# A change to a kernel

A Trainium2 kernel in Tile for eight cores. Each change is traced through the code before it is run; then its result is given, and at the end why.

## The inputs

From the reference program:

~~~python
D_MODEL = 1024
BATCH = 1
SEQ = 256
DEPTH = 2
CTX_LEN = 256
GRID_W = 64
ATTN_WIDTH = D_MODEL // 2
RWKV_WIDTH = D_MODEL - ATTN_WIDTH
ATTN_QK_DIM = 64
ATTN_V_DIM = 2 * ATTN_QK_DIM
ATTN_HEADS = ATTN_WIDTH // ATTN_V_DIM
ROPE_THETA = 10000.0
Q_BLOCK = 128
SUBLN_EPS = 1e-5
RWKV_HEAD = 64
RWKV_HEADS = RWKV_WIDTH // RWKV_HEAD
DECAY_LORA = 32
AAA_LORA = 32
MV_LORA = 32
GATE_LORA = 96
LNX_EPS = 64e-5
IN_SIZES = (ATTN_WIDTH, ATTN_WIDTH, ATTN_WIDTH,
            RWKV_WIDTH, RWKV_WIDTH, RWKV_WIDTH,
            2 * DECAY_LORA, 2 * AAA_LORA, GATE_LORA)
N_IN = sum(IN_SIZES)
D_FF = 2816
N_EXPERTS = 8
TOP_K = 2
D_FF_EXPERT = 3584
NORM_EPS = 1e-6
kernel_name = "hybrid_diffattn_rwkv7_moe_dit"
~~~

The reference program's inputs, by name, type and shape, before any split over the cores:

~~~text
x: bfloat16 [1, 256, 1024]
c: bfloat16 [1, 1024]
ctx: bfloat16 [1, 256, 1024]
c_ctx: bfloat16 [1024]
ada_w: bfloat16 [2, 1024, 6144]
ada_b: bfloat16 [2, 6144]
norm1_g: bfloat16 [2, 1024]
norm2_g: bfloat16 [2, 1024]
w_in: bfloat16 [2, 1024, 3296]
w_out: bfloat16 [2, 1024, 1024]
diff_lambda: bfloat16 [2, 4, 64]
subln_g: bfloat16 [2, 128]
rwkv_mu: bfloat16 [2, 3, 2, 512]
rwkv_w0: bfloat16 [2, 2, 512]
rwkv_w2: bfloat16 [2, 2, 32, 512]
rwkv_a0: bfloat16 [2, 2, 512]
rwkv_a2: bfloat16 [2, 2, 32, 512]
rwkv_v0: bfloat16 [1, 512]
rwkv_v1: bfloat16 [1, 512, 32]
rwkv_v2: bfloat16 [1, 32, 512]
rwkv_g2: bfloat16 [2, 96, 512]
rwkv_k_k: bfloat16 [2, 512]
rwkv_k_a: bfloat16 [2, 512]
rwkv_r_k: bfloat16 [2, 512]
lnx_w: bfloat16 [2, 512]
lnx_b: bfloat16 [2, 512]
ffn_w1: bfloat16 [1, 1024, 2816]
ffn_w3: bfloat16 [1, 1024, 2816]
ffn_w2: bfloat16 [1, 2816, 1024]
router_w: bfloat16 [1, 1024, 8]
exp_w1: bfloat16 [1, 8, 1024, 3584]
exp_w3: bfloat16 [1, 8, 1024, 3584]
exp_w2: bfloat16 [1, 8, 3584, 1024]
final_g: bfloat16 [1024]
~~~

## The kernel

This version passes the check below. Parts that the changes do not touch are left out, as marked.

~~~python
import contextlib
import math
import ml_dtypes
import numpy as np
import concourse.bass as bass
from concourse import mybir
BF = mybir.dt.bfloat16
HF = mybir.dt.float16
F32 = mybir.dt.float32
F32R = mybir.dt.float32r
I32 = mybir.dt.int32
A = mybir.AluOpType
F = mybir.ActivationFunctionType
AX = mybir.AxisListType
GROUPS = [list(range(8))]
KAPPA = -math.exp(-0.5)
HEADS8 = ("core_a", "core_b", "hbm")
def input_shard_spec():
    s = HEADS8
    return {
        "rwkv_w0": (None, None, s),
        "rwkv_w2": (None, None, None, s),
        "rwkv_a0": (None, None, s),
        "rwkv_a2": (None, None, None, s),
        "rwkv_v0": (None, s),
        "rwkv_v2": (None, None, s),
        "rwkv_g2": (None, None, s),
        "rwkv_k_k": (None, s),
        "rwkv_k_a": (None, s),
        "rwkv_r_k": (None, s),
        "lnx_w": (None, s),
        "lnx_b": (None, s),
        "ffn_w1": (None, None, s),
        "ffn_w3": (None, None, s),
        "ffn_w2": (None, s, None),
        "exp_w1": (None, s, None, None),
        "exp_w3": (None, s, None, None),
        "exp_w2": (None, s, None, None),
    }
def _tables():
    p = np.arange(128)
    P, Q = np.meshgrid(p, p, indexing="ij")
    chunk = (P // 64) == (Q // 64)
    blk = (P // 16) == (Q // 16)
    lt, le, gt, ge = P < Q, P <= Q, P > Q, P >= Q
    mfull = np.stack([np.stack([lt & chunk, le & chunk]), np.stack([gt & chunk, ge & chunk])])
    m16t = np.stack([lt & blk, gt & blk])
    m16 = np.stack([gt & blk, lt & blk])
    ml = np.stack([gt & chunk & ~blk, lt & chunk & ~blk])
    ident = np.eye(128)
    cen = np.concatenate([ident, ident - ((P // 64) == (Q // 64)) / 64.0], axis=1)
    rot = np.zeros((128, 128))
    for b in range(0, 128, 32):
# ... lines 54 to 56 left out
    tri = (P < Q).astype(float)
    iota = np.broadcast_to(np.arange(256), (128, 256))
    cols = [
        mfull.transpose(2, 0, 1, 3).reshape(128, 512),
# ... lines 61 to 64 left out
        tri,
        iota,
        cen,
    ]
    bft = np.concatenate([c.astype(np.float32) for c in cols], axis=1)
    inv = 10000.0 ** (-np.arange(0, 32, 2, dtype=np.float32) / 32)
    t = np.arange(256)
# ... lines 72 to 75 left out
    f32t = np.concatenate([np.tile(cos, (2, 1)), np.tile(sin, (2, 1))], axis=1)
    return bft.astype(ml_dtypes.bfloat16), f32t.astype(np.float32), ident.astype(ml_dtypes.bfloat16)
def kernel(tc, ins, outs):
    Kernel(tc, ins, outs).run()
class Kernel:
    def __init__(self, tc, ins, outs):
        self.tc, self.nc, self.ins, self.out = tc, tc.nc, ins, outs[0]
        self.n = 0
        self.stack = contextlib.ExitStack()
        self.tanhs, self.lnset, self.lnlast = [], None, None
    def T(self, pool, shape, dt, tag, bufs=None):
        self.n += 1
        key = (getattr(pool, "name", id(pool)), tag)
        kw = {} if bufs is None else {"bufs": bufs}
        return pool.tile(list(shape), dt, name=f"{tag}_{self.n}", tag=tag, **kw)
    def PS(self, tag, shape=(128, 512), dt=F32, bufs=None):
        bufs = {"n0": 3, "n1": 3}.get(tag, bufs)
        return self.T(self.psum, shape, dt, tag, bufs)
    def exchange(self, pairs, **kw):
        tc = self.tc
        with tc.collective(replica_groups=GROUPS, shared_outs=[o for o, _ in pairs], sems=len(pairs)) as cc:
            incs = [cc.remote_dma_broadcast_einops(o, i, remote_sem=s, **kw) for s, (o, i) in zip(cc.sems, pairs)]
            for s, inc, (o, _) in zip(cc.sems, incs, pairs):
                cc.wait_inc(s, inc, acquire=[o])
    def gather(self, *pairs):
        self.exchange(pairs, repeat="R p f -> S p R f")
    def a2a(self, *pairs):
        self.exchange(pairs, rearrange="R P S F -> S P R F")
    def warm(self, n, after, tag="pj"):
        ps = self.PS(tag)
        for j in range(n):
            i = self.nc.tensor.matmul(ps[:], lhsT=self.onesb[:], rhs=self.mfull, start=j == 0, stop=j == n - 1)
            if j == 0:
                self.nosync(i, *after)
    def nosync(self, later, *earlier):
        for e in earlier:
            if e is not None:
                self.after(later, e, sync=False)
    def logexp(self):
        i = self.nc.scalar.preload_act_table_set("natural_log_exp_and_others")
        self.nosync(i, *self.tanhs)
        self.tanhs = []
        self.lnset = i
    def tanh(self, out, in_, **kw):
        i = self.nc.scalar.activation(out=out, in_=in_, func=F.Tanh, **kw)
        self.tanhs.append(i)
        if self.lnlast is not None:
            self.nosync(i, self.lnlast)
        return i
    def rsqrt(self, out, in_, scale, eps):
        bias = 0.0 if eps is None else self.eps[eps][: out.shape[0], :]
        i = self.nc.scalar.activation(out=out, in_=in_, func=F.Ln, scale=scale, bias=bias)
        self.nosync(i, self.lnset)
        self.lnlast = self.nc.scalar.activation(out=out, in_=out, func=F.Exp, scale=-0.5)
    def run(self):
        tc = self.tc
        with tc.sbuf_pool(name="per", bufs=1) as per:
            self.per = per
            pscm = tc.psum_pool(name="ps", bufs=2)
            self.psum = pscm.__enter__()
            with tc.sbuf_pool(name="ffn", bufs=1) as self.ffnp:
                with tc.sbuf_pool(name="l0", bufs=1) as self.wp:
                    adap = tc.sbuf_pool(name="adap", bufs=1, side="right")
                    self.adap = adap.__enter__()
                    with tc.sbuf_pool(name="emb", bufs=1) as self.emb:
                        self.setup()
                    def between():
                        self.own_tokens()
                        yield
                        yield from self.setup2()
                        adap.__exit__(None, None, None)
                        self.wl1 = self.enter(tc.sbuf_pool(name="wl1", bufs=1, side="right"))
                        self.layer1_tiles()
                    with tc.sbuf_pool(name="o0", bufs=1) as op:
                        with tc.sbuf_pool(name="m0", bufs=1) as pool:
                            self.mixer(0, pool, op, between)
                        self.mixer_out(0, op)
                self.ewp = self.enter(tc.sbuf_pool(name="ewp", bufs=1, side="right"))
                self.layer0()
            with tc.sbuf_pool(name="o1", bufs=1) as op:
                with tc.sbuf_pool(name="m1", bufs=1, reuse_waits="tile") as pool:
                    H1 = self.norm_gather(pool, 1, 0, 64, "h1")
                    self.h = lambda k, s: H1[k // 4][:, :, k % 4, 32 * s : 32 * s + 32]
                    self.hall = lambda k: H1[k // 4][:, :, k % 4, :].rearrange("p r (s t) -> p s r t", s=2)
                    self.mixer(1, pool, op)
                with tc.sbuf_pool(name="moe", bufs=1, reuse_waits="tile") as self.mp:
                    self.moe_buffers()
                    self.mixer_out(1, op)
                    H3 = self.norm_gather(self.mp, 1, 1, 32, "h3")
                    pscm.__exit__(None, None, None)
                    with tc.psum_pool(name="mps", bufs=1, reuse_waits="tile") as self.psum:
                        self.moe(H3)
                    with tc.psum_pool(name="fps", bufs=1, reuse_waits="tile") as self.psum:
                        self.combine()
            self.stack.close()
    def enter(self, cm):
        return self.stack.enter_context(cm)
    def load(self, out, in_, after=None):
        i = self.nc.sync.dma_start(out=out, in_=in_)
        if after is not None:
            self.after(i, after)
        return i
    def after(self, later, earlier, sync=True):
        cls = mybir.DependencyClass.Sync if sync else mybir.DependencyClass.NoSync
        info = mybir.DependencyInfo(cls, mybir.DependencyReason.DATA)
        self.tc.add_manual_dep(later.ins, earlier.ins.name, info, reason="paced load")
    def setup(self):
        nc, ins, per, wp = self.nc, self.ins, self.per, self.wp
        T = self.T
# ... lines 185 to 191 left out
        idt = T(per, [128, 128], BF, "idt")
        self.idb = idt[:]
        raA = T(self.emb, [32, 128], BF, "raA")
        raB = T(self.emb, [38, 128], BF, "raB")
# ... lines 196 to 222 left out
        idf = T(per, [128, 128], F32, "idf")
        idh = T(per, [128, 128], HF, "idh")
        id2 = T(per, [128, 64], F32, "id2")
        w0 = T(per, [1, 2, 128], BF, "w0row")
# ... lines 227 to 229 left out
        for e in (1e-6, 1e-5, 64e-5):
            t = T(per, [128, 1], F32, f"eps{len(self.eps)}")
            v.memset(t[:], e)
            self.eps[e] = t
        v.memset(onesb[:], 1.0)
        v.tensor_copy(out=onesr[:], in_=onesb[:])
        v.tensor_copy(out=idh[:], in_=idt[:])
        v.tensor_copy(out=idf[:], in_=idt[:])
        for d in range(2):
            v.tensor_copy(out=id2[64 * d : 64 * d + 64, :], in_=idt[64 * d : 64 * d + 64, 64 * d : 64 * d + 64])
        self.onesr, self.onesb, self.idf, self.idh, self.id2 = onesr, onesb, idf[:], idh, id2[:]
        pc = T(per, [128, 166], F32, "pc")
        pa = self.PS("n0", (128, 32), BF)
# ... lines 243 to 248 left out
        th = T(per, [128, 2, 8], F32, "cth")
# ... lines 250 to 257 left out
        M = T(per, [128, 2, 6, 8, 2], F32, "M")
# ... lines 259 to 285 left out
        self.rotm, self.trim, self.iota = cb[:, 1280:1408], cb[:, 1408:1536], cb[:, 1536:1792]
# ... lines 287 to 316 left out
        nc.scalar.copy(out=ph[0:64, :], in_=pb[:, 0:19])
        nc.scalar.copy(out=ph[64:128, :], in_=pb[:, 0:19])
# ... lines 319 to 338 left out
    def diags(self, l, pool):
        nc, T, der, ph = self.nc, self.T, self.der, self.ph
        for j in (1, 2, 0):
            t = T(pool, [128, 3, 128], HF, f"mixd{l}{j}")
            c = 6 * l + 2 * j
            for i, co in enumerate((der[:, 3 * l + j : 3 * l + j + 1], ph[:, c : c + 1], ph[:, c + 1 : c + 2])):
                x = (nc.gpsimd if l else nc.vector).tensor_scalar(out=t[:, i, :], in0=self.idh[:], scalar1=co, scalar2=None, op0=A.mult)
                if l:
                    self.nosync(x, self.bhlast)
            self.mixd[l, j] = t
    def setup2(self):
        nc, ins, per, wp, T = self.nc, self.ins, self.per, self.wp, self.T
# ... lines 351 to 359 left out
        self.after(red, self.hlast, sync=False)
# ... lines 361 to 385 left out
        tp = self.PS("pj", (128, 512), BF)
        for q in range(4):
            nc.tensor.transpose(tp[:, q * 128 : q * 128 + 128], wvr[:, q * 128 : q * 128 + 128], self.idb)
        nc.scalar.copy(out=wvt[:].rearrange("p q n -> p (q n)"), in_=tp[:])
# ... lines 390 to 392 left out
        nc.scalar.copy(out=pay2[:, 20:68].bitcast(HF), in_=ep[:, 0:96])
# ... lines 394 to 415 left out
    def layer1_tiles(self):
        self.win.append(self.T(self.wl1, [128, 8, 800], BF, "win1"))
        self.wo.append(self.T(self.wl1, [128, 8, 1024], BF, "wo1"))
    def load_layer1(self, gate):
        self.load_win(self.wl1, 1, gate, gate, self.win[1])[1]()
    def load_wout1(self, gate):
        self.load(self.wo[1][:], self.ins["w_out"][1].rearrange("(k p) n -> p k n", p=128), gate)
    def expert_prefetch(self):
        self.ew = [self.ins[f"exp_w{i}"][0, 0] for i in (1, 3, 2)]
        self.wt = [self.T(self.ewp, [128, 4096], BF, f"ew{j}") for j in range(8)]
    def chunk_loads(self, lo, hi, gate):
        for j in range(lo, hi):
            self.chunk_load(j, j, gate)
    def moe_buffers(self):
        self.wt += [self.T(self.mp, [128, 4096], BF, f"ew{j}") for j in range(8, 12)]
    def chunk(self, j, slot):
        w = self.wt[slot][:]
        return w.rearrange("p (k n) -> p k n", k=4 if j % 3 == 2 else 8)
    def chunk_load(self, j, slot, gate=None):
        f, w = divmod(j, 3)
        src = self.ew[w]
        src = src[f * 512 : f * 512 + 512, :] if w == 2 else src[:, f * 512 : f * 512 + 512]
        self.load(self.chunk(j, slot), src.rearrange("(k p) n -> p k n", p=128), gate)
    def coef(self, l, which):
        nc = self.nc
        M, g = self.M, (self.g1, self.g2)[which]
        a = self.T(self.per, [128, 8, 2], F32, f"coef{l}{which}")
        nc.vector.tensor_scalar(out=a[:], in0=M[:, l, 3 * which + 1], scalar1=1.0, scalar2=None, op0=A.add)
        i = nc.vector.tensor_tensor(out=a[:], in0=a[:], in1=g[:, 8 * l : 8 * l + 8].unsqueeze(2).to_broadcast([128, 8, 2]), op=A.mult)
        self.AB[l, which] = (a, M[:, l, 3 * which])
        return i
    def modmm(self, sc, ada, t0, nt, dst):
        nc = self.nc
        ps = self.PS("pj")
        for j in range(nt):
            for k in range(8):
                nc.tensor.matmul(ps[:, 4 * j : 4 * j + 4], lhsT=ada[:, k, (t0 + j) * 128 : (t0 + j + 1) * 128], rhs=sc[:, k, :], start=k == 0, stop=k == 7)
        st = self.T(self.per, [128, 12, 4], F32, "mst", 2)
        nc.vector.tensor_copy(out=st[:, 0:nt, :].rearrange("p t c -> p (t c)"), in_=ps[:, 0 : 4 * nt])
        return nc.vector.tensor_tensor(out=dst.rearrange("p (t s) -> p t s", s=2), in0=st[:, 0:nt, 0:2], in1=st[:, 0:nt, 2:4], op=A.add)
    def load_win(self, pool, l, a1=None, a2=None, w=None):
        W = self.ins["w_in"][l].rearrange("(k p) n -> p k n", p=128)
        pid, half = self.pid, self.half
        w = w or self.T(pool, [128, 8, 800], BF, f"win{l}")
        G = W[:, :, 0:3072].rearrange("p k (g n) -> p k g n", n=512)
        self.load(w[:, :, 448:672], W[:, :, 3072:3296], a1)
        for dst, g in ((256, 4), (384, 5), (128, 3), (0, 0), (64, 1)):
            self.load(w[:, :, dst : dst + 64], G[:, :, g, bass.ds(pid * 64, 64)], a1 if g == 4 else a2)
        self.load(w[:, :, 672:800], W[:, :, bass.ds(half * 128 + 1024, 128)], a2)
        def rest():
            self.nc.gpsimd.tensor_copy(out=w[:, :, 320:384], in_=w[:, :, 256:320])
            self.nc.gpsimd.tensor_copy(out=w[:, :, 192:256], in_=w[:, :, 128:192])
        return w, rest
    def load_head_small(self, l):
        nc, ins, per, T = self.nc, self.ins, self.per, self.T
# ... lines 471 to 496 left out
        nc, wp, T = self.nc, self.wp, self.T
# ... lines 498 to 536 left out
    def own_tokens(self):
        nc, T, pid = self.nc, self.T, self.pid
        xown = self.xown
        X = T(self.per, [128, 8, 64], F32, "X")
        tp = self.PS("pj", (128, 8, 64), BF)
        for k in range(8):
            nc.tensor.transpose(tp[:, k, :], xown[:, k * 128 : k * 128 + 128], self.idb[0:64, 0:64])
        nc.scalar.copy(out=X[:], in_=tp[:])
        self.X = X
    def proj(self, l, c0, m, lo=0, halves=False, tag="pj"):
        nc = self.nc
        ps = self.PS(tag)
# ... lines 549 to 558 left out
    def proj2(self, l, c0):
        ps = self.PS("pj")
        w = self.win[l]
        for k in range(8):
            self.nc.tensor.matmul(ps[:], lhsT=w[:, k, c0 : c0 + 128], rhs=self.hall(k), start=k == 0, stop=k == 7)
            if k == 3:
                yield
        return ps
    def attn_proj(self, l, st):
        nc, wk, T = self.nc, self.sk, self.T
        v = nc.vector
        ps = yield from self.proj2(l, 0)
        if l == 0:
            nc.scalar.copy(out=st["qT"][:, 0:256], in_=ps[0:64, 0:256])
        nc.scalar.copy(out=st["kT"][:, 0:256], in_=ps[64:128, 0:256])
        qk = T(wk, [128, 256], HF, "qk")
        nc.scalar.copy(out=qk[:], in_=ps[:, 256:512])
# ... lines 576 to 586 left out
        nc.scalar.copy(out=vT[:], in_=vp[:])
        yield
        tp = self.PS("pj", (128, 512), HF)
        for i in range(4):
            nc.tensor.transpose(tp[:, i * 128 : i * 128 + 128], vT[:, i * 128 : i * 128 + 128], self.idh)
        nc.scalar.copy(out=st["V"][:], in_=tp[:])
        yield
    def attn(self, l, st, s, snd):
        nc, wk, T = self.nc, self.sk, self.T
# ... lines 596 to 623 left out
    def mix(self, pool, ps, l, j, lo=0, hi=512, tag="pj"):
        nc = self.nc
        x = self.T(pool, [128, 512], HF, "mx")
        nc.scalar.copy(out=x[:, lo:hi], in_=ps[:, lo:hi])
        o = self.PS(tag)
        d = self.mixd[l, j]
        nc.tensor.matmul(o[:, lo:hi], lhsT=d[:, 0, :], rhs=x[:, lo:hi], start=True, stop=False)
        for c in range(lo, hi, 256):
            nc.tensor.matmul(o[:, c + 1 : c + 256], lhsT=d[:, 1, :], rhs=x[:, c : c + 255], start=False, stop=False)
            nc.tensor.matmul(o[:, c : c + 255], lhsT=d[:, 2, :], rhs=x[:, c + 1 : c + 256], start=False, stop=c + 256 >= hi)
        return o
    def sigmoid(self, out, in_, bias=0.0):
        act = self.nc.scalar.activation
        i = act(out=out, in_=in_, func=F.Exp, scale=-1.0, bias=bias)
        self.nosync(i, self.lnset)
        act(out=out, in_=out, func=F.Ln, bias=1.0)
        self.lnlast = act(out=out, in_=out, func=F.Exp, scale=-1.0)
    def rwkv_prep(self, l, R):
        nc, wk, T = self.nc, self.wk, self.T
        v, ph, der = nc.vector, self.ph, self.der
        g = nc.gpsimd
        def W(tag, dt=F32, rows=128, n=512):
            return T(wk if tag in keep else self.pk, [rows, n], dt, tag, 1)
        keep = {"bT", "kT_", "bh", "kh", "ah", "kd", "At", "Rr", "e2"}
        mm = nc.tensor.matmul
# ... lines 649 to 694 left out
        self.lnlast = nc.scalar.activation(out=e2[:], in_=E[:], func=F.Exp, scale=KAPPA)
        PC = T(wk, [128, 8], F32, "PC")
# ... lines 697 to 710 left out
        nc.scalar.copy(out=ah[:], in_=At[:])
# ... lines 712 to 720 left out
    def rwkv_prep2(self, l, R):
        nc, wk, T, sk = self.nc, self.wk, self.T, self.sk
        v, g, ph, der = nc.vector, nc.gpsimd, self.ph, self.der
        mm = nc.tensor.matmul
# ... lines 725 to 754 left out
        VC = R["Vt"]
        tp = self.PS("pj")
        for i in range(2):
            mm(tp[:, i * 256 : i * 256 + 256], lhsT=vb[:, i * 128 : i * 128 + 128], rhs=self.cen, start=True, stop=True)
        nc.scalar.copy(out=VC[:].rearrange("p i c s k -> p (i c s k)"), in_=tp[:])
# ... lines 760 to 764 left out
        nc.scalar.copy(out=r[:, lo_:], in_=r2[:, lo_:])
# ... lines 766 to 774 left out
    def rwkv_seg(self, l, s, need_y, R):
        nc, wk, T = self.nc, self.sk, self.T
        v = nc.vector
        mm = nc.tensor.matmul
        AA = (R["At"], R["Rr"])
        tok = lambda i: slice(256 * s + 128 * i, 256 * s + 128 * i + 128)
        tag = f"n{s}"
        NB = lambda: self.PS(tag)
        na = 2 if need_y else 1
        hs = [slice(0, 64), slice(64, 128)]
        def inter(lhs, rhs, n):
            out = []
            for d in range(2):
                b = NB()
                for i in range(2):
                    mm(b[:, 256 * i : 256 * i + n], lhsT=lhs(hs[d], i), rhs=rhs(hs[d], i), start=True, stop=True)
                out.append(b[:].rearrange("p (i a t) -> p i a t", i=2, a=2))
            return out
        DT = T(wk, [128, 2, 2, 128], HF, "DT", 2)
# ... lines 794 to 801 left out
        def cross(a):
            out = []
            for d in range(2):
                b = NB()
                for j in range(2):
                    for i in range(2):
                        mm(b[:, 256 * j + 128 * i : 256 * j + 128 * i + 128], lhsT=key[j][hs[d], tok(i)], rhs=AA[a][hs[d], tok(i)], start=True, stop=True)
                out.append(b[:].rearrange("p (j i t) -> p j i t", j=2, i=2))
            return out
# ... lines 811 to 813 left out
        Y = T(wk, [128, 4, 128], HF, "Y1", 3)
# ... lines 815 to 825 left out
        def level(lev, Y, Pc, Pt):
# ... lines 827 to 829 left out
            NP = T(wk, [128, 4, 128], HF, "NP", 3)
            nc.scalar.copy(out=cat(NP), in_=ps[:])
            NT = None
            if lev < 2:
# ... lines 834 to 836 left out
                NT = T(wk, [128, 4, 128], HF, "NT", 3)
# ... lines 838 to 841 left out
            Z = T(wk, [128, 4, 128], HF, "Y1", 3)
# ... lines 843 to 848 left out
        tp = self.PS(tag, (128, 2, 384), HF)
# ... lines 850 to 853 left out
        BK = T(wk, [128, 2, 2, 128], HF, "BK", 2)
        nc.scalar.copy(out=Rt[:, :, :, 0, :].rearrange("p d i k -> p i d k"), in_=tp[:, :, 0:128].rearrange("p i (d k) -> p i d k", d=2))
        nc.scalar.copy(out=BK[:].rearrange("p i b k -> p i (b k)"), in_=tp[:, :, 128:384])
# ... lines 857 to 864 left out
        nc.scalar.copy(out=Rt[:, :, :, 1, :], in_=av[:, 0:256].rearrange("p (d i k) -> p d i k", d=2, i=2))
# ... lines 866 to 869 left out
        ps = NB()
# ... lines 871 to 874 left out
        M = T(wk, [128, 4, 128], HF, "Mm", 2)
        nc.scalar.copy(out=cat(M), in_=ps[:])
        ps = NB()
# ... lines 878 to 881 left out
        def step(x, add):
            ps = NB()
            if add is not None:
                mm(ps[:], lhsT=self.idh[:], rhs=cat(add), start=True, stop=False)
            for j in range(4):
                mm(ps[:, j * 128 : j * 128 + 128], lhsT=M[:, j, :], rhs=x[:, j, :], start=add is None, stop=add is None or j == 3)
            return ps
# ... lines 889 to 896 left out
        Z = T(wk, [128, 4, 128], HF, "NT", 3)
        nc.scalar.copy(out=cat(Z), in_=step(R2, None)[:])
        yield
        ps = step(Z, R2)
        WU = T(wk, [128, 2, 2, 2, 64], HF, "WU", 2)
        pw = ps[:].rearrange("p (d i a k) -> p d i a k", d=2, i=2, a=2)
        nc.scalar.copy(out=WU[:, 0].rearrange("p i d k -> p d i k"), in_=pw[:, :, :, 0, :])
# ... lines 904 to 917 left out
        base = 4 * s
# ... lines 919 to 948 left out
        nc.scalar.copy(out=Sc[0:64, b, :], in_=S[0:64, b, :])
        nc.vector.tensor_copy(out=Sc[64:128, b, :], in_=S[64:128, b, :][:, ::-1, :])
    def rwkv_out(self, l, R, snd):
        nc, wk, T = self.nc, self.sk, self.T
        v, g = nc.vector, nc.gpsimd
        mm = nc.tensor.matmul
# ... lines 955 to 957 left out
        gp = self.PS("n1")
        V = R["V"]
# ... lines 960 to 975 left out
        nc.scalar.copy(out=rk[:], in_=gp[:, 256 : 256 + n])
        ga = T(wk, [128, n, 64], F32, "yga")
        nc.scalar.copy(out=ga[:].rearrange("p q k -> p (q k)"), in_=gp[:, 0 : 64 * n])
        pre = T(wk, [128, n, 64], F32, "ypre")
        for s in segs:
# ... lines 981 to 988 left out
        yc = T(wk, [128, n, 64], F32, "yc")
        nc.scalar.activation(out=sq[:], in_=y3, func=F.Square)
        v.tensor_tensor(out=yc[:], in0=y3, in1=ga[:], op=A.mult)
        v.tensor_reduce(out=vs[:], in_=sq[:], axis=AX.X, op=A.add)
        self.rsqrt(vs[:], vs[:], 1.0 / 64, 64e-5)
        v.tensor_tensor(out=yc[:], in0=yc[:], in1=bc(vs[:]), op=A.mult)
# ... lines 995 to 998 left out
        tp = self.PS("n0", (128, 256), HF)
        for i in range(2):
            nc.tensor.transpose(tp[:, i * 128 : i * 128 + 128], ob[:, i].rearrange("p s k -> p (s k)"), self.idh)
        nc.scalar.copy(out=snd[:], in_=tp[:].rearrange("p (r t) -> p r t", t=32))
    def mixer(self, l, pool, op, between=None):
        nc, T, tc = self.nc, self.T, self.tc
# ... lines 1005 to 1009 left out
        R = {}
        with tc.sbuf_pool(name=f"pk{l}", bufs=1, reuse_waits="tile") as self.pk:
            self.rwkv_prep(l, R)
        def attn_all():
            yield from self.attn_proj(l, st)
            for s in range(l, 2):
                yield from self.attn(l, st, s, sa)
            self.a2a((ra[:], sa[:]))
            yield from self.wout_attn(l, op, ra, na)
        def seg(s):
            yield from self.rwkv_seg(l, s, s >= l, R)
            if s == 0:
                yield from self.rwkv_chain(0, 0, R)
        with tc.sbuf_pool(name=f"sk{l}", bufs=1, reuse_waits="tile") as self.sk:
            gens = [(0, seg(0)), (0, seg(1)), (0, self.rwkv_prep2(l, R)), (2, attn_all())]
            if between is not None:
                gens.append((6, between()))
            n = 0
            while gens:
                for x in list(gens):
                    if x[0] <= n and next(x[1], gens) is gens:
                        gens.remove(x)
                n += 1
# ... lines 1033 to 1035 left out
    def mixer_out(self, l, op):
        na = 64 if l == 0 else 32
        rr = self.T(op, [128, 8, 32], HF, "rrc")
        self.a2a((rr[:], self.sr[:]))
        self.wout_rwkv(l, op, rr, na)
    def wout_attn(self, l, pool, ra, na):
        nc, T = self.nc, self.T
# ... lines 1043 to 1046 left out
        sq = T(pool, [128, 4, na], BF, "osq")
        nc.scalar.activation(out=sq[:], in_=oT[:], func=F.Square)
        yield
        st = self.PS("pj")
# ... lines 1051 to 1056 left out
        ps = self.PS("pj")
# ... lines 1058 to 1061 left out
        for hf in range(2):
            self.resid(pool, l, 2, ps[:, 4 * na * hf : 4 * na * hf + 4 * na], na, hf)
    def wout_rwkv(self, l, pool, rr, na):
        nc, T = self.nc, self.T
# ... lines 1066 to 1072 left out
        if l:
            self.chunk_load(8, 8, x)
        w = self.wo[l]
        for hf in range(2):
# ... lines 1077 to 1081 left out
    def seg_bc(self, t, na, hf):
        t = t[:, 4 * hf : 4 * hf + 4, :]
        if na == 64:
            return t.unsqueeze(3).to_broadcast([128, 4, 2, 32])
        return t[:, :, 1:2].to_broadcast([128, 4, 32])
    def xview(self, t, na):
        if na == 64:
            return t.rearrange("p k (s t) -> p k s t", s=2)
        return t
    def xhalf(self, na, hf):
        return self.X[:, 4 * hf : 4 * hf + 4, 64 - na : 64]
    def resid(self, pool, l, typ, ps, na, hf):
        nc = self.nc
        t = self.T(pool, [128, 4, na], F32, "rsd", 2)
        X = self.xhalf(na, hf)
        psv = ps.rearrange("p (k t) -> p k t", k=4)
        nc.vector.tensor_tensor(out=self.xview(t[:], na), in0=self.xview(psv, na), in1=self.seg_bc(self.M[:, l, typ], na, hf), op=A.mult)
        nc.vector.tensor_tensor(out=X, in0=X, in1=t[:], op=A.add)
    def norm(self, pool, na, a, b, outs):
        nc, T = self.nc, self.T
        ps = self.PS("n0")
        xs = []
        for hf in range(2):
            X = self.xhalf(na, hf)
            sq = T(pool, [128, 4, na], BF, "nsq", 2)
            nc.scalar.activation(out=sq[:], in_=X, func=F.Square)
            x = T(pool, [128, 4, na], F32, "nxs", 2)
            nc.gpsimd.tensor_tensor(out=self.xview(x[:], na), in0=self.xview(X, na), in1=a(hf), op=A.mult)
            xs.append(x)
            for k in range(4):
                self.normmm = nc.tensor.matmul(ps[:, 0:na], lhsT=self.onesb[:], rhs=sq[:, k, :], start=hf == 0 and k == 0, stop=hf == 1 and k == 3)
        rb = T(pool, [128, na], F32, "nrb")
        self.rsqrt(rb[:], ps[:, 0:na], 1.0 / 1024, 1e-6)
        for hf in range(2):
            x = xs[hf]
            nc.vector.tensor_tensor(out=x[:] if b is not None else outs[hf], in0=x[:], in1=rb[:].unsqueeze(1).to_broadcast([128, 4, na]), op=A.mult)
            if b is not None:
                nc.vector.tensor_tensor(out=self.xview(outs[hf], na), in0=self.xview(x[:], na), in1=b(hf), op=A.add)
    def norm_mod(self, pool, l, which, na, outs):
        a, b = self.AB[l, which]
        self.norm(pool, na, lambda hf: self.seg_bc(a[:], na, hf), lambda hf: self.seg_bc(b, na, hf), outs)
    def norm_gather(self, pool, l, which, na, tag):
        h = [self.T(pool, [128, 4, na], HF, f"{tag}s{i}") for i in range(2)]
        H = [self.T(pool, [128, 8, 4, na], HF, f"{tag}g{i}") for i in range(2)]
        self.norm_mod(pool, l, which, na, [x[:] for x in h])
        self.warm(12, [self.normmm], "n1")
        self.gather(*((H[i][:].rearrange("p r k t -> p r (k t)"), h[i][:].rearrange("p k t -> p (k t)")) for i in range(2)))
        return H
    def layer0(self):
        nc, tc, T = self.nc, self.tc, self.T
        with tc.sbuf_pool(name="f0", bufs=1, reuse_waits="tile") as pool:
            H2 = self.norm_gather(pool, 0, 1, 64, "h2")
            f1, f3, f2 = self.ffn
            g = T(pool, [128, 3, 512], HF, "fg")
            for f in range(3):
# ... lines 1137 to 1141 left out
                if f == 0:
                    self.load_layer1(x)
                    self.expert_prefetch()
                th = T(pool, [128, 512], F32, "fth", 2)
                self.tanh(th[:m], pa[:m, :], scale=0.5)
                nc.vector.scalar_tensor_tensor(out=th[:m], in0=th[:m], scalar=1.0, in1=pa[:m, :], op0=A.add, op1=A.mult)
                nc.vector.scalar_tensor_tensor(out=g[:m, f, :], in0=th[:m], scalar=0.5, in1=pb[:m, :], op0=A.mult, op1=A.mult)
            self.logexp()
            snd = [T(pool, [128, 8, 4, 64], HF, f"fsnd{hf}") for hf in range(2)]
# ... lines 1151 to 1160 left out
            for hf in range(2):
                ps = self.PS("pj")
                for r in range(8):
                    x = nc.tensor.matmul(ps[:, 0:256], lhsT=self.idb, rhs=rcv[hf][:, r].rearrange("p d t -> p (d t)"), start=r == 0, stop=r == 7)
                self.resid(pool, 0, 5, ps[:, 0:256], 64, hf)
    def moe(self, H):
        tc, nc, T, mp = self.tc, self.nc, self.T, self.mp
        v = nc.vector
        mm = nc.tensor.matmul
        Hk = T(mp, [128, 8, 256], HF, "Hk")
        for i in range(2):
            v.tensor_copy(out=Hk[:, 4 * i : 4 * i + 4, :].rearrange("p k (r t) -> p r k t", r=8), in_=H[i][:])
        Hv = lambda t, k: Hk[:, k, 128 * t : 128 * t + 128]
        lp = self.PS("y2")
        for t in range(2):
            for k in range(8):
                mm(lp[:, 16 * t : 16 * t + 9], lhsT=Hv(t, k), rhs=self.rwt[:, k, :], start=k == 0, stop=k == 7)
        lg = T(mp, [128, 2, 9], F32, "lg")
        first = v.tensor_copy(out=lg[:], in_=lp[:, 0:32].rearrange("p (t e) -> p t e", t=2)[:, :, 0:9])
        for j in range(9, 12):
            self.chunk_load(j, j, first)
        htm = T(mp, [128, 2, 1024], HF, "htm")
        for t in range(2):
            tp = self.PS(f"y{t}", (128, 1024), HF)
            for k in range(8):
                nc.tensor.transpose(tp[:, k * 128 : k * 128 + 128], Hv(t, k), self.idh)
            nc.scalar.copy(out=htm[:, t, :], in_=tp[:])
        mx = T(mp, [128, 2, 8], F32, "mx")
        for t in range(2):
            v.max(out=mx[:, t, :], in_=lg[:, t, 0:8])
        sel = T(mp, [128, 2], F32, "sel")
        selb = T(mp, [128, 2], BF, "selb")
        v.tensor_tensor(out=sel[:], in0=lg[:, :, 8], in1=mx[:, :, 1], op=A.is_ge)
        v.tensor_copy(out=selb[:], in_=sel[:])
        pp = self.PS("y3")
        mm(pp[:, 0:1], lhsT=self.trim, rhs=selb[:, 0:1], start=True, stop=True)
        mm(pp[:, 1:2], lhsT=self.onesb[:], rhs=selb[:, 0:1], start=True, stop=False)
        mm(pp[:, 1:2], lhsT=self.trim, rhs=selb[:, 1:2], start=False, stop=True)
        mm(pp[:, 2:3], lhsT=self.onesb[:], rhs=selb[:, 0:1], start=True, stop=False)
        mm(pp[:, 2:3], lhsT=self.onesb[:], rhs=selb[:, 1:2], start=False, stop=True)
        pos = T(mp, [128, 2], F32, "pos")
        cnt = T(mp, [128, 1], I32, "cnt")
        v.tensor_copy(out=cnt[:], in_=pp[:, 2:3])
        v.tensor_copy(out=pos[:], in_=pp[:, 0:2])
        n = nc.values_load(cnt[0:1, 0:1], min_val=0, max_val=256)
        PM = T(mp, [128, 2, 256], HF, "PM")
        for t in range(2):
            v.tensor_scalar(out=PM[:, t, :], in0=self.iota, scalar1=pos[:, t : t + 1], scalar2=sel[:, t : t + 1], op0=A.is_equal, op1=A.mult)
        self.snd = [T(mp, [128, 8, 4, 32], BF, f"msnd{i}") for i in range(2)]
        with tc.If(n > 112) as cmp:
            self.experts(0, 192, htm, PM, lg, mx)
            with tc.If(n > 192):
                self.experts(192, 64, htm, PM, lg, mx, again=True)
        with cmp.Else():
            self.experts(0, 112, htm, PM, lg, mx)
    def gates(self, lg, mx, PM):
        nc, T, mp = self.nc, self.T, self.mp
        v = nc.vector
        ex = T(mp, [128, 2, 2], F32, "ex")
        v.tensor_tensor(out=ex[:, 0, :], in0=lg[:, :, 8], in1=mx[:, :, 0], op=A.subtract)
        v.tensor_tensor(out=ex[:, 1, :], in0=mx[:, :, 1], in1=mx[:, :, 0], op=A.subtract)
        e = nc.scalar.activation(out=ex[:], in_=ex[:], func=F.Exp)
        self.lnlast = e
        cb = T(mp, [128, 2], F32, "cmb")
        v.tensor_scalar(out=cb[:], in0=ex[:, 1, :], scalar1=1.0, scalar2=None, op0=A.add)
        v.reciprocal(out=cb[:], in_=cb[:])
        v.tensor_tensor(out=cb[:], in0=cb[:], in1=ex[:, 0, :], op=A.mult)
        PW = T(mp, [128, 2, 256], HF, "PW")
        for t in range(2):
            v.tensor_scalar(out=PW[:, t, :], in0=PM[:, t, :], scalar1=cb[:, t : t + 1], scalar2=None, op0=A.mult)
        return PW
    def experts(self, base, n, htm, PM, lg, mx, again=False):
        nc, T, mp = self.nc, self.T, self.mp
        v = nc.vector
        mm = nc.tensor.matmul
        blocks = [(o, min(128, n - o)) for o in range(0, n, 128)]
        per = 4 if n <= 128 else 2
        hs = T(mp, [128, 8, n], HF, f"hs{n}")
        for k0 in range(0, 8, per):
            gp = self.PS("g", bufs=4)
            for k in range(per):
                for t in range(2):
                    mm(gp[:, k * n : k * n + n], lhsT=htm[:, t, (k0 + k) * 128 : (k0 + k + 1) * 128], rhs=PM[:, t, base : base + n], start=t == 0, stop=t == 1)
            (nc.scalar.copy if k0 % (2 * per) else v.tensor_copy)(out=hs[:, k0 : k0 + per, :], in_=gp[:, 0 : per * n].rearrange("p (k t) -> p k t", k=per))
        PW = self.gates(lg, mx, PM)
        PT = []
        for b, (o, m) in enumerate(blocks):
            tp = self.PS(f"y{b}", (128, 256), HF)
            for t in range(2):
                nc.tensor.transpose(tp[:m, t * 128 : t * 128 + 128], PW[:, t, base + o : base + o + m], self.idh)
            pt = T(mp, [128, 256], HF, f"PT{b}")
            nc.scalar.copy(out=pt[:m], in_=tp[:m])
            PT.append(pt)
        y = [[self.PS(f"y{2 * b + hf}") for hf in range(2)] for b in range(len(blocks))]
        for f in range(7):
            slot = [(3 * f + i) % 12 for i in range(3)]
            if again:
                for i in range(3):
                    self.chunk_load(3 * f + i, slot[i])
            w1, w3, w2 = (self.chunk(3 * f + i, slot[i]) for i in range(3))
            for m0 in range(0, 4, per):
                pa, pb = self.PS("g", bufs=4), self.PS("g", bufs=4)
                for w, ps in ((w1, pa), (w3, pb)):
                    for m in range(per):
                        for k in range(8):
                            mm(ps[:, m * n : m * n + n], lhsT=w[:, k, (m0 + m) * 128 : (m0 + m + 1) * 128], rhs=hs[:, k, :], start=k == 0, stop=k == 7)
                th = T(mp, [128, 448], F32, "eth", 2)
                pn = per * n
                self.tanh(th[:, 0:pn], pa[:, 0:pn], scale=0.5)
                v.scalar_tensor_tensor(out=th[:, 0:pn], in0=th[:, 0:pn], scalar=1.0, in1=pa[:, 0:pn], op0=A.add, op1=A.mult)
                gb = T(mp, [128, 448], BF, "egb", 2)
                v.scalar_tensor_tensor(out=gb[:, 0:pn], in0=th[:, 0:pn], scalar=0.5, in1=pb[:, 0:pn], op0=A.mult, op1=A.mult)
                for m in range(per):
                    for b, (o, c) in enumerate(blocks):
                        for hf in range(2):
                            mm(y[b][hf][:c, :], lhsT=gb[:, m * n + o : m * n + o + c], rhs=w2[:, m0 + m, hf * 512 : hf * 512 + 512], start=f == 0 and m0 + m == 0, stop=f == 6 and m0 + m == 3)
            if not again:
                for j in range(12 + 3 * f, min(15 + 3 * f, 21)):
                    self.chunk_load(j, j - 12)
        ys = []
        for b, (o, c) in enumerate(blocks):
            t = T(mp, [128, 1024], BF, f"eys{b}")
            nc.scalar.copy(out=t[:c, 0:512], in_=y[b][0][:c, :])
            v.tensor_copy(out=t[:c, 512:1024], in_=y[b][1][:c, :])
            ys.append(t)
        for k in range(4):
            op = self.PS("g", bufs=4)
            for i in range(2):
                for b, (o, c) in enumerate(blocks):
                    mm(op[:, 256 * i : 256 * i + 256], lhsT=ys[b][:c, (2 * k + i) * 128 : (2 * k + i + 1) * 128], rhs=PT[b][:c], start=b == 0, stop=b == len(blocks) - 1)
            dst = self.snd[k // 2][:, :, 2 * (k % 2) : 2 * (k % 2) + 2, :]
            src = op[:].rearrange("p (k r t) -> p r k t", k=2, r=8)
            if again:
                for i in range(2):
                    v.tensor_tensor(out=dst[:, :, i], in0=src[:, :, i], in1=dst[:, :, i], op=A.add)
            else:
                (nc.scalar.copy if k % 2 else v.tensor_copy)(out=dst, in_=src)
    def combine(self):
        self.logexp()
        nc, T, tc, mp = self.nc, self.T, self.tc, self.mp
        mm = nc.tensor.matmul
        rcv = [T(mp, [128, 8, 4, 32], BF, f"mrcv{i}") for i in range(2)]
        flat = lambda x: x[:].rearrange("p r d t -> p r (d t)")
        self.a2a(*((flat(rcv[i]), flat(self.snd[i])) for i in range(2)))
        for hf in range(2):
            ps = self.PS(f"c{hf}")
            for r in range(8):
                mm(ps[:, 0:128], lhsT=self.idb, rhs=rcv[hf][:, r].rearrange("p d t -> p (d t)"), start=r == 0, stop=r == 7)
            self.resid(mp, 1, 5, ps[:, 0:128], 32, hf)
        fin = T(mp, [128, 8, 32], BF, "fin")
        gf = lambda hf: self.gf[:, 4 * hf : 4 * hf + 4].unsqueeze(2).to_broadcast([128, 4, 32])
        self.norm(mp, 32, gf, None, [fin[:, 0:4, :], fin[:, 4:8, :]])
        ot = T(mp, [32, 1024], BF, "ot")
        for hf in range(2):
            tp = self.PS(f"t{hf}", (32, 512), BF)
            for k in range(4):
                nc.tensor.transpose(tp[:, k * 128 : k * 128 + 128], fin[:, 4 * hf + k, :], self.idb)
            (nc.vector.tensor_copy if hf else nc.scalar.copy)(out=ot[:, 512 * hf : 512 * hf + 512], in_=tp[:])
        OT = [self.wt[i][0:32, :].rearrange("p (r d) -> p r d", r=8) for i in range(2)]
        self.gather(*((OT[i], ot[:, 512 * i : 512 * i + 512]) for i in range(2)))
        for i in range(2):
            nc.sync.dma_start(out=self.out[0].rearrange("(r p) d -> p r d", p=32)[:, :, 512 * i : 512 * i + 512], in_=OT[i])
~~~

## The check

Each version is built for the chip and then run in the instruction-level simulator with its race detector on. The run must end, and the outputs must be finite and agree with the reference within bounds. A version can fail by a data race, a semaphore race, a deadlock, NaN or inf, wrong values, a read of memory that it has not written, or a refusal by the build. The simulator fills memory that was never written with NaN and refuses most reads of bytes that still belong to an earlier tile. Tile gives a tile its slot at its first write; tiles of one tag take their slots in the order in which the code first writes them, while other ready work may be reordered; a deadlock over slots is found when the kernel is built.

## Change 1, to the kernel above

~~~diff
--- before.py
+++ after.py
@@ -12,6 +12,7 @@
 A = mybir.AluOpType
 F = mybir.ActivationFunctionType
 AX = mybir.AxisListType
+CAPS = (96, 112, 128, 144, 160, 176, 208, 256)
 GROUPS = [list(range(8))]
 KAPPA = -math.exp(-0.5)
 HEADS8 = ("core_a", "core_b", "hbm")
@@ -1199,28 +1200,40 @@
         mm(pp[:, 2:3], lhsT=self.onesb[:], rhs=selb[:, 0:1], start=True, stop=False)
         mm(pp[:, 2:3], lhsT=self.onesb[:], rhs=selb[:, 1:2], start=False, stop=True)
         pos = T(mp, [128, 2], F32, "pos")
-        cnt = T(mp, [128, 1], I32, "cnt")
-        v.tensor_copy(out=cnt[:], in_=pp[:, 2:3])
+        cnt = T(mp, [1, 1], I32, "cnt")
+        cmp = T(mp, [1, 8], F32, "cmp")
+        nf = T(mp, [1, 1], F32, "nf")
+        v.tensor_copy(out=nf[:], in_=pp[0:1, 2:3])
+        v.tensor_scalar(out=cmp[:, 0:5], in0=self.iota[0:1, 96:161:16], scalar1=nf[:], scalar2=None, op0=A.is_lt)
+        v.tensor_scalar(out=cmp[:, 5:7], in0=self.iota[0:1, 176:209:32], scalar1=nf[:], scalar2=None, op0=A.is_lt)
+        v.tensor_reduce(out=nf[:], in_=cmp[:, 0:7], axis=AX.X, op=A.add)
+        v.tensor_copy(out=cnt[:], in_=nf[:])
         v.tensor_copy(out=pos[:], in_=pp[:, 0:2])
-        n = nc.values_load(cnt[0:1, 0:1], min_val=0, max_val=256)
+        idx = nc.values_load(cnt[0:1, 0:1], min_val=0, max_val=len(CAPS) - 1)
+        tc.switch_hint({e: idx for e in mybir.ALL_ENGINES}, len(CAPS), "tokens")
         PM = T(mp, [128, 2, 256], HF, "PM")
         for t in range(2):
             v.tensor_scalar(out=PM[:, t, :], in0=self.iota, scalar1=pos[:, t : t + 1], scalar2=sel[:, t : t + 1], op0=A.is_equal, op1=A.mult)
         self.snd = [T(mp, [128, 8, 4, 32], BF, f"msnd{i}") for i in range(2)]
-        with tc.If(n > 112) as cmp:
-            self.experts(0, 192, htm, PM, lg, mx)
-            with tc.If(n > 192):
-                self.experts(192, 64, htm, PM, lg, mx, again=True)
-        with cmp.Else():
-            self.experts(0, 112, htm, PM, lg, mx)
+        hs = T(mp, [128, 8, 256], HF, "hs")
+        self.pick(htm, PM, hs, 0, 128)
+        for i in tc.Switch(idx, len(CAPS), hint="tokens"):
+            self.experts(CAPS[i], htm, PM, lg, mx, hs)
+    def pick(self, htm, PM, hs, o, n):
+        per = max(d for d in (1, 2, 4, 8) if d * n <= 512)
+        for j, k0 in enumerate(range(0, 8, per)):
+            gp = self.PS("g", bufs=4)
+            for k in range(per):
+                for t in range(2):
+                    self.nc.tensor.matmul(gp[:, k * n : k * n + n], lhsT=htm[:, t, (k0 + k) * 128 : (k0 + k + 1) * 128], rhs=PM[:, t, o : o + n], start=t == 0, stop=t == 1)
+            (self.nc.scalar.copy if j % 2 else self.nc.vector.tensor_copy)(out=hs[:, k0 : k0 + per, o : o + n], in_=gp[:, 0 : per * n].rearrange("p (k t) -> p k t", k=per))
     def gates(self, lg, mx, PM):
         nc, T, mp = self.nc, self.T, self.mp
         v = nc.vector
         ex = T(mp, [128, 2, 2], F32, "ex")
         v.tensor_tensor(out=ex[:, 0, :], in0=lg[:, :, 8], in1=mx[:, :, 0], op=A.subtract)
         v.tensor_tensor(out=ex[:, 1, :], in0=mx[:, :, 1], in1=mx[:, :, 0], op=A.subtract)
-        e = nc.scalar.activation(out=ex[:], in_=ex[:], func=F.Exp)
-        self.lnlast = e
+        nc.scalar.activation(out=ex[:], in_=ex[:], func=F.Exp)
         cb = T(mp, [128, 2], F32, "cmb")
         v.tensor_scalar(out=cb[:], in0=ex[:, 1, :], scalar1=1.0, scalar2=None, op0=A.add)
         v.reciprocal(out=cb[:], in_=cb[:])
@@ -1229,72 +1242,78 @@
         for t in range(2):
             v.tensor_scalar(out=PW[:, t, :], in0=PM[:, t, :], scalar1=cb[:, t : t + 1], scalar2=None, op0=A.mult)
         return PW
-    def experts(self, base, n, htm, PM, lg, mx, again=False):
+    def experts(self, n, htm, PM, lg, mx, hs):
         nc, T, mp = self.nc, self.T, self.mp
         v = nc.vector
         mm = nc.tensor.matmul
         blocks = [(o, min(128, n - o)) for o in range(0, n, 128)]
         per = 4 if n <= 128 else 2
-        hs = T(mp, [128, 8, n], HF, f"hs{n}")
-        for k0 in range(0, 8, per):
-            gp = self.PS("g", bufs=4)
-            for k in range(per):
+        wide = n > 128
+        if wide:
+            self.pick(htm, PM, hs, 128, n - 128)
+        PT = []
+        def weights():
+            PW = self.gates(lg, mx, PM)
+            for b, (o, m) in enumerate(blocks):
+                tp = self.PS("g", (128, 256), HF, bufs=4)
                 for t in range(2):
-                    mm(gp[:, k * n : k * n + n], lhsT=htm[:, t, (k0 + k) * 128 : (k0 + k + 1) * 128], rhs=PM[:, t, base : base + n], start=t == 0, stop=t == 1)
-            (nc.scalar.copy if k0 % (2 * per) else v.tensor_copy)(out=hs[:, k0 : k0 + per, :], in_=gp[:, 0 : per * n].rearrange("p (k t) -> p k t", k=per))
-        PW = self.gates(lg, mx, PM)
-        PT = []
-        for b, (o, m) in enumerate(blocks):
-            tp = self.PS(f"y{b}", (128, 256), HF)
-            for t in range(2):
-                nc.tensor.transpose(tp[:m, t * 128 : t * 128 + 128], PW[:, t, base + o : base + o + m], self.idh)
-            pt = T(mp, [128, 256], HF, f"PT{b}")
-            nc.scalar.copy(out=pt[:m], in_=tp[:m])
-            PT.append(pt)
-        y = [[self.PS(f"y{2 * b + hf}") for hf in range(2)] for b in range(len(blocks))]
+                    nc.tensor.transpose(tp[:m, t * 128 : t * 128 + 128], PW[:, t, o : o + m], self.idh)
+                pt = T(mp, [128, 256], HF, f"PT{b}")
+                nc.scalar.copy(out=pt[:m], in_=tp[:m])
+                PT.append(pt)
+        dper = 512 // n
+        y = [self.PS(f"y{j}") for j in range(-(-8 // dper) if wide else 2)]
         for f in range(7):
-            slot = [(3 * f + i) % 12 for i in range(3)]
-            if again:
-                for i in range(3):
-                    self.chunk_load(3 * f + i, slot[i])
-            w1, w3, w2 = (self.chunk(3 * f + i, slot[i]) for i in range(3))
+            w1, w3, w2 = (self.chunk(3 * f + i, (3 * f + i) % 12) for i in range(3))
             for m0 in range(0, 4, per):
                 pa, pb = self.PS("g", bufs=4), self.PS("g", bufs=4)
                 for w, ps in ((w1, pa), (w3, pb)):
                     for m in range(per):
                         for k in range(8):
-                            mm(ps[:, m * n : m * n + n], lhsT=w[:, k, (m0 + m) * 128 : (m0 + m + 1) * 128], rhs=hs[:, k, :], start=k == 0, stop=k == 7)
-                th = T(mp, [128, 448], F32, "eth", 2)
+                            mm(ps[:, m * n : m * n + n], lhsT=w[:, k, (m0 + m) * 128 : (m0 + m + 1) * 128], rhs=hs[:, k, 0:n], start=k == 0, stop=k == 7)
+                th = T(mp, [128, 512], F32, "eth", 2)
                 pn = per * n
                 self.tanh(th[:, 0:pn], pa[:, 0:pn], scale=0.5)
                 v.scalar_tensor_tensor(out=th[:, 0:pn], in0=th[:, 0:pn], scalar=1.0, in1=pa[:, 0:pn], op0=A.add, op1=A.mult)
-                gb = T(mp, [128, 448], BF, "egb", 2)
+                gb = T(mp, [128, 512], BF, "egb", 2)
                 v.scalar_tensor_tensor(out=gb[:, 0:pn], in0=th[:, 0:pn], scalar=0.5, in1=pb[:, 0:pn], op0=A.mult, op1=A.mult)
                 for m in range(per):
-                    for b, (o, c) in enumerate(blocks):
+                    start, stop = f == 0 and m0 + m == 0, f == 6 and m0 + m == 3
+                    g = gb[:, m * n : m * n + n]
+                    if wide:
+                        for d in range(8):
+                            o = d % dper * n
+                            mm(y[d // dper][:, o : o + n], lhsT=w2[:, m0 + m, d * 128 : d * 128 + 128], rhs=g, start=start, stop=stop)
+                    else:
                         for hf in range(2):
-                            mm(y[b][hf][:c, :], lhsT=gb[:, m * n + o : m * n + o + c], rhs=w2[:, m0 + m, hf * 512 : hf * 512 + 512], start=f == 0 and m0 + m == 0, stop=f == 6 and m0 + m == 3)
-            if not again:
-                for j in range(12 + 3 * f, min(15 + 3 * f, 21)):
-                    self.chunk_load(j, j - 12)
-        ys = []
-        for b, (o, c) in enumerate(blocks):
-            t = T(mp, [128, 1024], BF, f"eys{b}")
-            nc.scalar.copy(out=t[:c, 0:512], in_=y[b][0][:c, :])
-            v.tensor_copy(out=t[:c, 512:1024], in_=y[b][1][:c, :])
-            ys.append(t)
+                            mm(y[hf][:n, :], lhsT=g, rhs=w2[:, m0 + m, hf * 512 : hf * 512 + 512], start=start, stop=stop)
+            if f == 0:
+                weights()
+            for j in range(12 + 3 * f, min(15 + 3 * f, 21)):
+                self.chunk_load(j, j - 12)
+        cp = [nc.scalar.copy, v.tensor_copy]
+        ys = [T(mp, [128, 1024], BF, f"eys{b}") for b in range(len(blocks))]
+        if wide:
+            yt = T(mp, [128, 8, 256], BF, "yt")
+            for j, t in enumerate(y):
+                e = min(8, dper * j + dper)
+                cp[j % 2](out=yt[:, dper * j : e, 0:n], in_=t[:, 0 : (e - dper * j) * n].rearrange("p (d t) -> p d t", t=n))
+            for b, (o, c) in enumerate(blocks):
+                tp = self.PS("g", (128, 1024), BF, bufs=4)
+                for d in range(8):
+                    nc.tensor.transpose(tp[:c, d * 128 : d * 128 + 128], yt[:, d, o : o + c], self.idb)
+                for hf in range(2):
+                    cp[hf](out=ys[b][:c, 512 * hf : 512 * hf + 512], in_=tp[:c, 512 * hf : 512 * hf + 512])
+        else:
+            for hf in range(2):
+                cp[hf](out=ys[0][:n, 512 * hf : 512 * hf + 512], in_=y[hf][:n, :])
         for k in range(4):
             op = self.PS("g", bufs=4)
             for i in range(2):
                 for b, (o, c) in enumerate(blocks):
                     mm(op[:, 256 * i : 256 * i + 256], lhsT=ys[b][:c, (2 * k + i) * 128 : (2 * k + i + 1) * 128], rhs=PT[b][:c], start=b == 0, stop=b == len(blocks) - 1)
             dst = self.snd[k // 2][:, :, 2 * (k % 2) : 2 * (k % 2) + 2, :]
-            src = op[:].rearrange("p (k r t) -> p r k t", k=2, r=8)
-            if again:
-                for i in range(2):
-                    v.tensor_tensor(out=dst[:, :, i], in0=src[:, :, i], in1=dst[:, :, i], op=A.add)
-            else:
-                (nc.scalar.copy if k % 2 else v.tensor_copy)(out=dst, in_=src)
+            cp[1 - k % 2](out=dst, in_=op[:].rearrange("p (k r t) -> p r k t", k=2, r=8))
     def combine(self):
         self.logexp()
         nc, T, tc, mp = self.nc, self.T, self.tc, self.mp
~~~

### Trace

1. The hunks, in the diff's order.
- `CAPS` is added: eight token capacities.
- In `moe`, the `cnt` tile shrinks to [1, 1]. New tiles `cmp` [1, 8] and `nf` [1, 1] turn the count into an index. `tc.switch_hint` and `tc.Switch` replace the two nested `If`s. A shared `hs` [128, 8, 256] is filled before the switch by the new `pick`, through PSUM tag `g`.
- `gates` no longer records its Exp in `self.lnlast`.
- `experts` loses `base` and `again`. Its `wide` branch (n > 128) keeps the down projection transposed in tiles `y0`..`y3`, several column groups per bank. `weights()` runs after f == 0 and takes its PSUM from tag `g`. `eth` and `egb` grow to 512 columns.
- The tail of `experts` adds `yt` and transposes, and drops the accumulating write into `snd`.

2. Does the index choose a sufficient capacity? `96:161:16` names 96, 112, 128, 144, 160, five values for `cmp[:, 0:5]`. `176:209:32` names 176 and 208, two values for `cmp[:, 5:7]`. `is_lt` gives 1 where the capacity is below the count. Count 96 gives 0 and `CAPS[0]` = 96. Count 97 gives 1 and 112. Count 129 gives 3 and 144. Count 209 gives 7 and 256. The reduction reads only 0:7, so the unwritten column 7 of `cmp` is never read.

3. Are the new Vector operands legal? `iota` is a bfloat16 SBUF view and its integers up to 208 are exact. `nf[:]` is a one-partition fp32 scalar. `nf` is overwritten by the reduction only after both comparisons read it, and Tile tracks that dependence. `v.tensor_copy(out=nf[:], in_=pp[0:1, 2:3])` has a single PSUM input. The reduction accumulates in fp32.

4. `hs`: who writes what each case reads? `self.pick(htm, PM, hs, 0, 128)` has per = 4, so k0 = 0 and 4, each filling 4 × 128 = 512 fp32 columns, one bank. That writes columns 0..127 for all eight k. Case 96 reads 0:96. Case 144 first calls `pick(..., 128, 16)`: per = 8, one trip, 128 columns, writing 128..143. Case 176 adds 48 columns, per = 8, 384 fp32. Case 208 adds 80, per = 4, 320 fp32. Case 256 adds 128, per = 4. `rhs=hs[:, k, 0:n]` is covered by writes in every case.

5. PSUM count: `g` has 4 buffers and `y0`..`y3` one each, making 8 banks. Wide n = 144 or 160 gives dper = 3 and three `y` tiles. n = 176, 208 or 256 gives dper = 2 and four. The largest column end is 2 × 256 = 512 or 3 × 160 = 480. The bfloat16 tile (128, 1024) on tag `g` is 2048 bytes, one bank.

6. Could tag `g` make a slot cycle when `weights()` comes between the f trips? In the narrow case the order is `pa`, `pb`, `tp`, `pa`, `pb`. Each `pa` and `pb` is released after the Tanh and two Vector operations, and `tp` after its copy into `pt`. None of these readers needs a later `g` tile, so the rotation drains.

7. SBUF growth: the old `hs112`, `hs192` and `hs64` took 1792 + 3072 + 1024 = 5888 bytes. The new `hs` takes 4096 and `yt` 4096. `eth` grows by 2 × 256 = 512 and `egb` by 2 × 128 = 256 bytes. The net is about 3 KiB, plus small tiles. The total depends on tiles in left-out lines, so it cannot be formed.

8. Removed edge: without `self.lnlast = e`, the Tanh instructions in a case take a NoSync edge to the last Exp of the preceding norm, outside the switch. The Exp reading `ex` still has its data dependences. Its position after a Tanh concerns table loads, and the Trainium skill's page "ScalarE: Activation LUTs" lists exp and tanh in one set. How the builder treats an edge into a case is not shown, nor are the internals of `tc.Switch` and its hint. No finding rests on either.

9. Narrow case by hand, n = 112. At f = 0, m = 0, `y[hf][:n, :]` is the full bank of `y0` or `y1`, with one start each. The middle trip f = 3 uses chunks 9, 10, 11 in slots 9, 10, 11 without start. At f = 6, m = 3 stop is set. Each bank has a single group, and `pt` is ready before `op` uses it. For n = 128, pn = 512 fits `eth` and `egb`. Chunks 12 to 20 are reloaded into slots 0 to 8 after the trips that read them. This path gives the intended sum.

10. Wide case by hand, n = 144, dper = 3. At f = 0, m0 + m = 0, `start` is true for every d. `mm(y[0][:, 0:144], ..., start=True)` writes d = 0. Then d = 1 writes `y[0][:, 144:288]`, also with start, and d = 2 writes `y[0][:, 288:432]` with start. All three groups share one bank and all four quadrants, and all stay open until f = 6. Does the second start disturb the first group?

11. The Trainium skill's page "PSUM — Partial Sum Buffer" says that a first-matmul flag clears the written bits, though not the data, of the entire 2 KiB bank on the quadrants written. It also says that two open groups there cannot both use it. So after d = 2's start only columns 288:432 of `y0` have their bits set. At m = 1, d = 0 runs with start False, finds clear bits and overwrites. The m = 0 product is lost. d = 1 loses its m = 0 product the same way, while d = 2 keeps it.

12. The other banks repeat this: d = 3 and 4 lose in `y1`, d = 6 in `y2`. With n = 176, 208 or 256, d = 0, 2, 4 and 6 lose theirs. The lost term is the first 128 of the 3584 hidden rows, missing from 4 or 5 of the 8 output blocks. On the chip the results are finite. PE order within one bank of one tile is program order, so this holds on every schedule once a wide case runs.

13. Do `pa`, `gp` and `op` share the fault? For `pa`, the k loop is inside the m loop, so the group for one m is complete before the next start. `pick` closes t = 0, 1 before the next k. `op` closes its b loop before the next i. A later start clears bits only and leaves finished data, so all three are sound.

14. The tail of the wide case: for n = 144, `y2` holds d = 6, 7, e = 8, and 288 columns are copied. The blocks are (0, 128) and (128, 16). `yt[:, d, 128:144]` is written before its transpose, and `ys[1][:16]` and `PT[1][:16]` are what `op` reads. No unwritten read appears.

15. Is a wide case reached? Eight experts with top 2 over 256 tokens give a mean of 64 per expert, and a core must exceed 128. The inputs' counts are not shown. Tokens of a segment share the modulation shift from `self.AB`, which pushes the router logits the same way, so skew is plausible. The capacities from 144 to 256 and the old branch above 112 also allow for such counts.

16. Weighing: the only fault found is the lost first partial sums in wide cases, certain there and absent in narrow ones. On the chip it would appear as finite outputs that miss the reference. If every core stays at 128 tokens or fewer, the riskiest remaining access is `hs[:, k, 0:n]`, closed by `pick(..., 0, 128)`. The forecast is wrong values, with reserve for an input that never enters a wide case.

Verdict before the run: it gives wrong values (chance of passing: 36 in 100).

### Result

The version passed the check.

## Why change 1 passed

A near version deadlocked:

~~~text
concourse.bass_interp.DeadlockException: Deadlock detected!
Core 0, ins I-2763, BassTileSwitchBlock from kernel.py::1220 deadlocked waiting for instruction I-2848, InstActivation from kernel.py::1236 to start in instruction I-2763
Core 0, ins I-2763, BassTileSwitchBlock from kernel.py::1220 deadlocked waiting for instruction I-7319, InstActivation from kernel.py::1236 to start in instruction I-2763
Core 0, ins I-8936, BassTilePoolBoundary (release boundary of pool mps) from kernel.py::167 deadlocked waiting for instruction I-5176, InstMatmult from kernel.py::1274 to complete in instruction I-8936
[cut]
~~~

From that version to this one:

~~~diff
--- before.py
+++ after.py
@@ -1234,6 +1234,5 @@
         v.tensor_tensor(out=ex[:, 0, :], in0=lg[:, :, 8], in1=mx[:, :, 0], op=A.subtract)
         v.tensor_tensor(out=ex[:, 1, :], in0=mx[:, :, 1], in1=mx[:, :, 0], op=A.subtract)
-        e = nc.scalar.activation(out=ex[:], in_=ex[:], func=F.Exp)
-        self.lnlast = e
+        nc.scalar.activation(out=ex[:], in_=ex[:], func=F.Exp)
         cb = T(mp, [128, 2], F32, "cmb")
         v.tensor_scalar(out=cb[:], in0=ex[:, 1, :], scalar1=1.0, scalar2=None, op0=A.add)
~~~

The fragile place is `self.tanh`, which adds a NoSync edge from each Tanh to whatever `self.lnlast` holds while the code is traced. This change moves `gates` into `weights()`, called under `if f == 0:` after that trip's Tanh. `tc.Switch` traces eight arms in turn.

With the near version's `self.lnlast = e`, the f = 0 Tanh of the second arm would be tied to the Exp of the first arm. That Exp stands inside the switch block, and the block itself waits for it to start, so it never starts. The message fits: `BassTileSwitchBlock` I-2763 waits for `InstActivation` I-2848, and for I-7319, "to start in instruction I-2763", both from the line holding that Exp. It does not name the waiting instruction. From the first arm on, however, the printed code turns `self.lnlast` into an edge only in `self.tanh`, and the repair drops nothing but the assignment, so the waiting instruction is a Tanh.

Here `gates` leaves `self.lnlast` alone, so every arm's Tanh points at the Exp of the last norm, outside the switch. The Exp still has its data dependences through `ex`. The deciding rule, from code and message together: no edge added by hand may tie an instruction in one arm to an instruction in another.

In the earlier kernel the same assignment was safe because `PW = self.gates(lg, mx, PM)` stood before the f loop, so each arm's Tanh met its own arm's Exp.

The trace in hindsight. Step 8 reached the right lines and passed over them: "Its position after a Tanh concerns table loads". It saw that the Tanh edges now lead outside the switch, but never asked where they would lead with `self.lnlast = e` kept. Tracing two arms through `self.tanh` and `weights()` would have shown the cross-arm edge and what the removal protects.

Steps 10 to 12 recount correctly, and the written-bits rule they cite stands in the skill page. Step 15 then treated a core with more than 128 tokens as plausible enough to forecast failure, though no count is printed. Likely no core took a wide arm in the check.

The suspected loss of partial sums is still in the passing version: five of eight blocks at n = 144 or 160, four at 176, 208 or 256. No run shown settles it, and the simulator pass does not clear it for a chip.

To carry over. When code traced once per `Switch` arm reads and sets Python state such as `self.lnlast` that becomes a dependency, follow the value from the end of one arm into the first use in the next, especially when the setter moves behind the reader. A fault in the values computed in some arms decides a run only if the inputs enter those arms.
